# A change to a kernel

A Trainium2 kernel in raw Bass. Each change is traced through the code before it is run; then its result is given, and at the end why.

## The inputs

From the reference program:

~~~python
D_MODEL = 1024
BATCH = 1
SEQ = 512
DEPTH = 2
DEC_BATCH = 8
DEC_SEQ = 4
PAST_LEN = 4096
PAGE_SIZE = 128
MIX_WIDTH = D_MODEL
H_GLA = 4
DV_GLA = (MIX_WIDTH // 2) // H_GLA
DK_GLA = DV_GLA // 2
GATE_RANK = 16
GATE_TEMP = 16.0
H_RET = 4
DK_RET = (MIX_WIDTH // 2) // H_RET
DV_RET = DK_RET
D_FF = ((8 * D_MODEL // 3 + 127) // 128) * 128
CHUNK = 64
ROPE_BASE = 10000.0
EPS = 1e-6
PROJ_SIZES = (H_GLA * DK_GLA, H_GLA * DK_GLA, H_GLA * DV_GLA, H_GLA * DV_GLA, GATE_RANK,
              H_RET * DK_RET, H_RET * DK_RET, H_RET * DV_RET, H_RET * DV_RET)
PROJ_COLS = sum(PROJ_SIZES)
kernel_name = "hymba_gla_retnet_macaron_step"
_drawn_inputs = setup_inputs
def setup_inputs(seed: int = 0) -> dict:
    key = jax.random.key(seed)
    ks = jax.random.split(key, 16)
    f = jnp.float32
    nrm = lambda k, shape, s: jax.random.normal(k, shape, f) * s
    return {
        "x_prompt": nrm(ks[0], (BATCH, SEQ, D_MODEL), 1.0),
        "x_sample": nrm(ks[1], (DEC_BATCH, DEC_SEQ, D_MODEL), 1.0),
        "state_gla": nrm(ks[2], (DEPTH, DEC_BATCH, H_GLA, DK_GLA, DV_GLA), 2.0),
        "state_ret": nrm(ks[3], (DEPTH, DEC_BATCH, H_RET, DK_RET, DV_RET), 2.0),
        "norm_g": 1.0 + nrm(ks[4], (DEPTH, 6, D_MODEL), 0.05),
        "w1_gu": nrm(ks[5], (DEPTH, D_MODEL, 2 * D_FF), D_MODEL ** -0.5),
        "w1_down": nrm(ks[6], (DEPTH, D_FF, D_MODEL), D_FF ** -0.5),
        "w2_gu": nrm(ks[7], (DEPTH, D_MODEL, 2 * D_FF), D_MODEL ** -0.5),
        "w2_down": nrm(ks[8], (DEPTH, D_FF, D_MODEL), D_FF ** -0.5),
        "w_in": nrm(ks[9], (DEPTH, D_MODEL, PROJ_COLS), D_MODEL ** -0.5),
        "w_a2": nrm(ks[10], (DEPTH, GATE_RANK, H_GLA * DK_GLA), GATE_RANK ** -0.5),
        "b_a": nrm(ks[11], (DEPTH, H_GLA * DK_GLA), 0.1),
        "gn_gla": 1.0 + nrm(ks[12], (DEPTH, H_GLA * DV_GLA), 0.05),
        "gn_ret": 1.0 + nrm(ks[13], (DEPTH, H_RET * DV_RET), 0.05),
        "w_out": nrm(ks[14], (DEPTH, MIX_WIDTH, D_MODEL), MIX_WIDTH ** -0.5),
    }
def setup_inputs(seed=0):
    import zlib
    import numpy as np
    out = dict(_drawn_inputs(seed))
    spreads = {}
    factors = {}
    for name, (base, spread) in spreads.items():
        noise = np.random.default_rng([zlib.crc32(name.encode()), seed]).standard_normal(out[name].shape)
        drawn = base * np.exp(spread * noise) if base else spread * noise
        out[name] = __import__('jax').numpy.asarray(drawn.astype(out[name].dtype))
    for name, factor in factors.items():
        out[name] = (out[name] * factor).astype(out[name].dtype)
    return out
~~~

## The kernel

This version passes the check below. Parts that the changes do not touch are left out, as marked.

~~~python
from contextlib import ExitStack
import concourse.bass as bass
from concourse import mybir
F32 = mybir.dt.float32
F32R = mybir.dt.float32r
U8 = mybir.dt.uint8
ALU = mybir.AluOpType
ACT = mybir.ActivationFunctionType
AX = mybir.AxisListType
P = 128
EPS = 1e-6
LN_EXP = "natural_log_exp_and_others"
GATE_TEMP = 16.0
SPLIT_SLOTS = 4
UNITS = 4
UNIT_KT = 8
CH = 128
LEVELS = (64, 32, 16, 8, 4, 2, 1)
PLAIN_GROUPS = 3
TERM_INPUTS = (4, 5, 6, 0, 1, 2, 3)
C_ORDER = ("c11", "u2", "u3", "u4_c22", "c12", "c21")
class Signal:
    def __init__(self, sem, per_layer):
        self.sem, self.per = sem, per_layer
    def at(self, l, i):
        return l * self.per + (i + 1)
def const_layout(HR, T, TS, NS):
    cols, at = {}, 0
# ... lines 29 to 31 left out
        cols[name] = (at, at + n)
        at += n
    return cols, at
def trunk_kernel(nc, x_prompt, x_sample, state_gla, state_ret, norm_g, w1_gu, w1_down, w2_gu, w2_down,
                 w_in, w_a2, b_a, gn_gla, gn_ret, w_out, consts, masks,
                 y_prompt, y_sample, gla_p, ret_p, gla_s, ret_s, gammas):
    DEPTH, NS, HG, DKG, DV = state_gla.shape
    HR, DKR = state_ret.shape[2:4]
    TP, D = x_prompt.shape[1:]
    DS = x_sample.shape[1]
    TS = NS * DS
    T = TP + TS
    HALF = T // 2
    TA = 2 * CH
    TOK = (slice(0, TA), slice(TA, T))
    KD = D // P
    KP = KD // 2
    FF = w1_down.shape[1]
    KF = FF // P
    GR = w_a2.shape[1]
    NCH = TP // CH
    HA = HG + HR
    QT = HG * DKG // P
# ... lines 55 to 60 stand in the diff
    V_GLA = DEPTH * NN * KD
    V_RET = V_GLA + DEPTH * HG
    V_BA = V_RET + DEPTH * HR
# ... lines 64 to 74 left out
    DOWN_GROUPS, OUT_GROUPS = KD, KD // UNITS
    UP = (0, PLAIN_GROUPS + DOWN_GROUPS + len(IN_GROUPS) + OUT_GROUPS)
    DOWN = (UP[0] + PLAIN_GROUPS, UP[1] + PLAIN_GROUPS)
    WIN = DOWN[0] + DOWN_GROUPS
    WOUT = WIN + len(IN_GROUPS)
    GROUPS = DOWN[1] + DOWN_GROUPS
    NL = len(LEVELS)
    TILE0 = 2 * PLAIN_GROUPS
    NPAIR = KF - TILE0
    TH = T // 2
    KH = KD // 2
    NTERM = len(TERM_INPUTS)
    FIRST_HIGH = 4
    LATE = (NTERM - FIRST_HIGH) * KH
# ... lines 89 to 103 left out
    S = NCH
# ... lines 105 to 112 left out
    STATS_AT, SUMS_AT = (2, 2, 4), 3
# ... lines 114 to 119 left out
    with ExitStack() as ctx:
        def sb(name, shape, dt=F32):
            return ctx.enter_context(nc.sbuf_tensor(name, shape, dt))
        def sem(name):
            return ctx.enter_context(nc.semaphore(name))
        def sig(name, per_layer):
            return Signal(sem(name), per_layer)
        def overlay(*tensors):
            out = []
            with ExitStack() as place:
                for name, shape, dt in tensors:
                    out.append(place.enter_context(nc.sbuf_tensor(name, shape, dt)))
            return out
        x = sb("x", [P, KD, T])
        raw = sb("raw", [P, UNITS, UNIT_KT, P])
        w_hi = sb("w_hi", [P, SPLIT_SLOTS, UNIT_KT // 2, P], F32R)
        w_lo = sb("w_lo", [P, SPLIT_SLOTS, UNIT_KT // 2, P], F32R)
# ... lines 137 to 144 stand in the diff
        sq = sb("sq", [P, 2, T])
        tmp = sb("tmp", [P, 2, T])
# ... lines 147 to 152 stand in the diff
        xs_hi, xs_lo = overlay(("xs_hi", [P, KD, T], F32R), ("xs_lo", [P, KD, T], F32R))
        y, = overlay(("y", [P, KD, T], F32))
        _, held = overlay(("ahead_of_held", [P, KD * T], F32), ("held", [P, HELD, 2, P], F32R))
        ret_state, gla_state, v_gla_s, v_split, k_split = overlay(
            ("ret_state", [P, HR, NS, DV], F32), ("gla_state", [P, QT, NS, DV], F32),
            ("v_gla_s", [TS, HG, P], F32), ("v_split", [P, HA, P], F32R),
            ("k_split", [P, HR * P + QT * P], F32R))
# ... lines 160 to 165 stand in the diff
        _, t_2 = overlay(("ahead_of_t_2", [P, (LATE + TILE0) * T], F32), ("t_2", [P, KH, TH], F32))
        _, xn = overlay(("ahead_of_xn", [P, (KF + 9) * T], F32), ("xn", [P, 4, KH, TH], F32))
        _, first_t1 = overlay(("ahead_of_first_t1", [P, (KF + 17) * T], F32), ("first_t1", [P, 2, KH, TH], F32R))
        _, first_t3_hi = overlay(("ahead_of_first_t3", [P, (KF - 2) * T], F32), ("first_t3_hi", [P, KH, TH], F32R))
        _, first_t3_lo = overlay(("ahead_of_first_t3_lo", [P, (KF + 9) * T], F32), ("first_t3_lo", [P, KH, TH], F32R))
# ... lines 171 to 192 left out
        _, y_out, o_lo, o_hi = overlay(("ahead_of_v_t", [P, 7 * QT * T + QT * HALF], F32), ("y_out", [P, KD, T], F32),
                                       ("o_lo", [P, HA, T], F32R), ("o_hi", [P, HA, T], F32R))
        assert KD == HA == 2 * HR
        _, x_sq = overlay(("ahead_of_g_t", [P, (7 * QT + HA) * T + QT * HALF], F32), ("x_sq", [P, KD, T], F32))
        _, q_lvl = overlay(("ahead_of_g_t2", [P, (7 * QT + HA) * T + QT * HALF], F32), ("q_lvl", [P, QT, HALF], F32))
        _, w_third = overlay(("ahead_of_a_gla", [P, (7 * QT + 2 * HA + 2 * HR) * T + QT * HALF], F32),
                             ("w_third", [P, UNIT_KT, 2, P], F32R))
        _, w_fourth = overlay(("ahead_of_fourth", [P, 7 * QT * T + QT * HALF - 2 * UNIT_KT * P], F32),
# ... lines 201 to 207 left out
        ps = ctx.enter_context(nc.psum_tensor("ps", [P, 8, 512], F32))
        ps_row = ps.rearrange("p b c -> p (b c)")
        def pair(i):
            at = 2 * i * 512 + 512 - TA
# ... lines 212 to 217 stand in the diff
        def c(name, parts=P):
            a, b = cc[name]
# ... lines 220 to 225 stand in the diff
        cos, sin = c("cos"), c("sin")
        def gain(l, n, k):
            return vecs[:, bass.ds(l * (NN * KD) + (n * KD + k), 1)]
        def post_gain(l, q, k):
            return vecs[:, bass.ds(l * (NN * KD) + ((2 * q + 1) * KD + k), 1)]
# ... lines 231 to 234 left out
        raw_ready = [sem(f"raw_ready{i}") for i in range(UNITS)]
# ... lines 236 to 238 left out
        split_used = [sem(f"split_used{i}") for i in range(SPLIT_SLOTS)]
# ... lines 240 to 248 left out
        Y_AT = (0, KD + 1, 2 * KD + 3)
        y_sq, y_read = sig("y_sq", 3 * KD + 4), sig("y_read", 3 * KD + 4)
# ... lines 251 to 258 left out
        pair_loaded = [sem(f"pair_loaded{u}") for u in range(UNITS)]
        sum_ready, term_high, term_done = sig("sum_ready", 2 * NPAIR * 4), sig("term_high", 2 * NPAIR * NTERM), sig("term_done", 2 * NPAIR * NTERM)
        outer_ready, inner_ready = sig("outer_ready", 2 * (3 * NPAIR - 1)), sig("inner_ready", 2 * (4 * NPAIR + 1))
        t1_moved, t3_moved = sig("t1_moved", 2 * 2), sig("t3_moved", 2 * 2)
        kept_ready, c_ready = sig("kept_ready", 2 * NPAIR), sig("c_ready", 2 * NPAIR * len(C_ORDER))
# ... lines 264 to 269 stand in the diff
        swapped, rot_parts, rotated = sig("swapped", 2 * HR), sig("rot_parts", 2 * HR), sig("rotated", 2 * HR)
        silu_done = sig("silu_done", HA)
# ... lines 272 to 297 left out
        def wait(eng, signal, l, i):
            eng.wait_ge(signal.sem, signal.at(l, i))
        def split_slot(u, half):
            return 2 * (u % 2) + half
        def half_units(kt):
            return (0, 0, (kt + 1) // 2), (1, (kt + 1) // 2, kt // 2)
        UNIT_ORDER = tuple((u, half) for u in range(UNITS) for half in range(2))
        PAIR_ORDER = ((0, 0), (1, 0), (0, 1), (1, 1)) + UNIT_ORDER[4:]
        def wait_unit(eng, g, u):
            eng.wait_ge(split_used[split_slot(u, 1)], 2 * g + (u // 2 + 2))
# ... lines 308 to 322 left out
        def wait_done(eng, l, f, n, j):
            wait(eng, term_done, l, (f * NPAIR + n) * NTERM + j)
# ... lines 325 to 331 left out
        def wait_c(eng, l, f, n, which):
            wait(eng, c_ready, l, (f * NPAIR + n) * len(C_ORDER) + C_ORDER.index(which))
        def wait_slot(eng, l, f, n, j):
            if n:
                wait_done(eng, l, f, n - 1, j)
            elif j < SPLIT_SLOTS:
                eng.wait_ge(split_used[j], 2 * plain_end(l, f) + 1)
            elif (l, f) != (0, 0):
                wait_done(eng, l, f - 1, NPAIR - 1, j)
# ... lines 341 to 351 left out
        def xb_part(c_, part, n):
            if c_ == 0 and n < T1_MOVE + 1 + part:
                return first_t1[:, part]
# ... lines 355 to 360 stand in the diff
            wait_unit(eng, l * GROUPS + (WIN + (t - 1) // UNITS), (t - 1) % UNITS)
        def y_buf(q):
            return y_out if q == 1 else y
        held_ends = [sum(DOWN_KT[:u + 1]) * 2 * P for u in HELD_UNITS]
        needs = [min(n for n, end in enumerate(held_ends) if end >= min((k + 1) * T, held_ends[-1])) for k in range(KD)]
# ... lines 366 to 373 left out
        def weight_place(u, half, k0, n, keep, own=None):
            if own is not None:
                return own[:, k0:k0 + n, 0, :], own[:, k0:k0 + n, 1, :]
            if keep:
                at = sum(DOWN_KT[:u]) + k0
# ... lines 379 to 390 left out
        def _(sp):
            sp.dma_start(cst[:, :], consts[:, 0:TAB0]).then_inc(loaded, 16)
            for c_ in range(NCH // 2):
                sp.dma_start(x_tok[:, c_, :], x_prompt[0, c_ * P:(c_ + 1) * P, :]).then_inc(x_loaded[c_], 16)
            def unit(g, u, rows, kt):
                sp.wait_ge(split_ready[split_slot(u, 1)], 2 * g + (u // 2 + 1))
                sp.sem_inc(units_issued, 1)
                sp.dma_start(raw[:, u, 0:kt, :], rows.rearrange("(k p) m -> p k m", p=P)).then_inc(raw_ready[u], 16)
            def k_parts(g, w, l, cols, kts):
                k0 = 0
                for u in range(UNITS):
                    unit(g, u, w[l, k0 * P:(k0 + kts[u]) * P, cols], kts[u])
                    k0 += kts[u]
            def load_next(l, f, n, e, w_gu, w_down):
                u = 2 * (n % 2) + e
                if n < 2:
                    sp.wait_ge(split_ready[split_slot(u, 1)], 2 * plain_end(l, f) + (u // 2 + 1))
                elif e == 0:
                    wait_sum(sp, l, f, n - 2, SUM_ORDER[min(n - 2, 2)][3])
                    wait_term(sp, l, f, n - 2, 1)
                else:
                    wait_term(sp, l, f, n - 2, 6)
                if n < NPAIR:
                    col = (TILE0 + n) * P + e * FF
# ... lines 415 to 423 stand in the diff
                sp.dma_start(h_away[2 * l + f, :, t - AWAY0, :], low_away[:, :].bitcast(F32)).then_inc(sent_away, 16)
            def fetch(l, f, part):
                wait_done(sp, l, f, NPAIR - 1, part)
                t0, t1 = AWAY0 + part * KH, min(AWAY0 + (part + 1) * KH, AWAY1)
# ... lines 428 to 433 stand in the diff
                        unit(l * GROUPS + UP[f] + i, u, w_gu[l, :, bass.ds(i * (2 * P) + (u // 2 * P + u % 2 * FF), P)], KD)
                for n in range(2):
                    for e in range(2):
                        load_next(l, f, n, e, w_gu, w_down)
                load_next(l, f, 2, 0, w_gu, w_down)
                for n in range(NPAIR):
                    load_next(l, f, n + 2, 1, w_gu, w_down)
                    if AWAY0 <= TILE0 + n - 1 < AWAY1:
# ... lines 442 to 456 stand in the diff
                    for u in range(UNITS):
                        unit(l * GROUPS + (WIN + j), u, w_in[l, :, col + u * P:col + (u + 1) * P], KD)
                for j in range(OUT_GROUPS):
                    for u in range(UNITS):
                        unit(l * GROUPS + (WOUT + j), u, w_out[l, :, j * (UNITS * P) + u * P:j * (UNITS * P) + (u + 1) * P], KD)
                    if j == 0:
                        sp.wait_ge(in_read.sem, l * NIN + NIN)
# ... lines 464 to 471 left out
            sp.wait_ge(y_copied, 4)
            sp.dma_start(y_rows[:, 0:2, :], y_tok[:, 0:2, :]).then_inc(stored, 16)
            sp.wait_ge(y_copied, 6)
            sp.dma_start(y_rows[:, 2:4, 0:W], y_tok[:, 2:4, 0:W]).then_inc(stored, 16)
            sp.wait_ge(y_copied_dve, 2)
            sp.dma_start(y_rows[:, 2:4, W:2 * W], y_tok[:, 2:4, W:2 * W]).then_inc(stored, 16)
# ... lines 478 to 482 left out
        def _(pool):
# ... lines 484 to 486 left out
            def group(g, kts, order=UNIT_ORDER, keep=(), own={}):
                for i, (u, half) in enumerate(order):
                    _, k0, n = half_units(kts[u])[half]
                    hi, lo = weight_place(u, half, k0, n, u in keep, own.get(u))
                    pool.wait_ge(hi_split, g * (2 * UNITS) + (i + 1))
                    pool.tensor_tensor(lo, raw[:, u, k0:k0 + n, :], hi.bitcast(F32), ALU.subtract)\
                        .then_inc(split_ready[split_slot(u, half)], 1)
# ... lines 494 to 499 left out
            def mask_queries(l):
# ... lines 501 to 507 left out
                for n, src, dst in ((QT, q_dec, q_gla_s), (HR, q_r, q_ret_s)):
                    for b0, nb in ((0, NS - 1), (NS - 1, 1)):
                        t0, at, step_ = TP + b0 * DS, b0 * (TS + DS), (TS + DS if nb > 1 else DS)
# ... lines 511 to 520 left out
            for l in range(DEPTH):
                for f in range(2):
# ... lines 523 to 525 left out
                    for n, j in POOL_LOWS:
                        if j == 6 and n + 1 < NPAIR:
                            wait_sum(pool, l, f, n + 1, 1)
                        elif j == 6:
                            wait(pool, h_ready, l, f * KF + TILE0 + n - 1)
# ... lines 531 to 538 stand in the diff
                        pool.tensor_tensor(a_w[:, :, GR:2 * GR], a_raw[:, :, :], a_w[:, :, 0:GR].bitcast(F32),
                                           ALU.subtract).then_inc(a_split.sem, 1)
                        group(l * GROUPS + WIN, FULL_KT, own=THIRD_OWN)
                        with pool.Fori(1, len(IN_GROUPS)) as i:
                            group(l * GROUPS + WIN + i, FULL_KT)
# ... lines 544 to 548 left out
        def _(pe):
            for s in range(SPLIT_SLOTS):
                pe.sem_inc(split_used[s], 1)
            def wait_split(g, u, half):
                pe.wait_ge(split_ready[split_slot(u, half)], 2 * g + (u // 2 + 3))
# ... lines 554 to 559 left out
            def unit(g, u, kt, hi, lo, k0, bank, first, last, before_k=None, halves=(0, 1), turn=0):
                for half, h0, n in half_units(kt):
                    if half not in halves:
                        continue
                    s = split_slot(u, half)
                    wait_split(g, u, half)
                    for k in range(n):
                        if before_k:
                            before_k(k0 + h0 + k)
                        mm = products(w_hi[:, s, k, :], w_lo[:, s, k, :], hi, lo, k0 + h0 + k, bank, first and h0 + k == 0,
                                      last and h0 + k == kt - 1, turn=turn)
                    mm.then_inc(split_used[s], 1)
# ... lines 572 to 650 left out
            def ffn(l, f):
                g0 = l * GROUPS + UP[f]
# ... lines 653 to 657 left out
                unit(g0, 3, KD, xs_hi, xs_lo, 0, 6, True, True,
                     before_k=lambda k: pre_stats(l, 2 * f) if k == SUMS_AT else None)
                for i in range(1, PLAIN_GROUPS):
                    for par in range(2):
                        wait(pe, up_scaled, l, f * TILE0 + 2 * i + par - 2)
# ... lines 663 to 665 left out
                wait_c(pe, l, f, NPAIR - 1, "u4_c22")
                def wait_h(k):
                    if not AWAY0 <= k < AWAY1:
                        wait(pe, h_ready, l, f * KF + k)
                    elif (k - AWAY0) % KH == 0:
                        pe.wait_ge(fetched[(k - AWAY0) // KH], 16 * (2 * l + f + 1))
                def down_tile(m, par, before_k=None):
                    k0 = 0
                    for u in range(UNITS):
# ... lines 675 to 690 stand in the diff
                for a, order in ((0, (0, 1, 2, 3)), (1, (3, 0, 1, 2))):
                    for u in order:
                        for half, h0, n in half_units(DOWN_KT[u]):
                            s = split_slot(u, half)
# ... lines 695 to 697 left out
                            for k in range(n):
                                kx = starts[u] + h0 + k
                                mm = products(wh[:, k, :], wl[:, k, :], h_hi, h_lo, kx, 2, u == order[0] and h0 + k == 0,
                                              u == order[-1] and h0 + k == DOWN_KT[u] - 1, parts=(a,), turn=LATE)
                                if k == n - 1 and a == (0 if u in HELD_UNITS else 1):
                                    mm.then_inc(split_used[s], 1)
# ... lines 704 to 742 left out
            def level_scores(l, n):
# ... lines 744 to 749 left out
                for c_ in range(NCH):
                    for hh in range(QT):
                        at = (c_ * QT + hh) * (CH // 2)
# ... lines 753 to 1046 left out
        def _(act):
# ... lines 1048 to 1060 left out
            def split_high(g, u, kts, halves_of=(0, 1), keep=False, own=None):
                for half in halves_of:
                    if half == 0:
                        act.wait_ge(raw_ready[u], g * 16 + 16)
                    _, k0, n = half_units(kts[u])[half]
                    if not keep and own is None:
                        act.wait_ge(split_used[split_slot(u, half)], 2 * g + (u // 2 + 1))
                    hi, _ = weight_place(u, half, k0, n, keep, own)
                    act.activation(hi, raw[:, u, k0:k0 + n, :], ACT.Copy).then_inc(hi_split, 1)
# ... lines 1070 to 1124 left out
            def xb_split(l, f, c_):
                if c_ in (4, 5):
                    wait(act, xn_ready, l, f * KD + (KH - 1 if c_ == 4 else KD - 1))
                else:
                    if c_ != 2:
                        wait(act, t_ready, l, f * 4 + {6: 2, 0: 1, 1: 3, 3: 4}[c_] - 1)
                    if c_ in (2, 3):
                        act.wait_ge(split_used[SPLIT_SLOTS - 1], 2 * plain_end(l, f) + 1)
                act.activation(xb_part(c_, 0, 0), xb_source(c_), ACT.Copy).then_inc(xb_high.sem, 1)
            def move_part(l, f, n):
                if n in (T3_MOVE, T3_MOVE + 1):
                    act.wait_ge(xb_ready.sem, xb_ready.at(l, f * NTERM + 4))
                    act.activation(xb[:, 1, n - T3_MOVE], xb_part(1, n - T3_MOVE, 0), ACT.Copy).then_inc(t3_moved.sem, 1)
                elif n in (T1_MOVE, T1_MOVE + 1):
                    act.wait_ge(xb_ready.sem, xb_ready.at(l, f * NTERM + 3))
                    act.activation(xb[:, 0, n - T1_MOVE], xb_part(0, n - T1_MOVE, 0), ACT.Copy).then_inc(t1_moved.sem, 1)
            def keep(l, f, n):
# ... lines 1142 to 1146 left out
                act.activation(kept, ps[:, 0, 0:TH], ACT.Copy).then_inc(kept_ready.sem, 1)
            def silu_pair(l, f, n):
                wait_c(act, l, f, n, "c12")
                act.activation(tmp[:, 0, :], tmp[:, 0, :], ACT.Silu).then_inc(pair_silu.sem, 1)
            def pair_high(l, f, n):
                wait(act, h_made, l, f * NPAIR + n)
# ... lines 1153 to 1159 stand in the diff
                    term_split(l, f, n, 6)
                    pair_high(l, f, n - 1)
# ... lines 1162 to 1177 left out
            def up(l, f):
# ... lines 1179 to 1196 left out
                    term_split(l, f, 0, j)
                for n in range(NPAIR):
# ... lines 1199 to 1205 stand in the diff
                g = first_group(l + q // 2, (q + 1) % 3)
                for u, half in units:
                    split_high(g, u, FULL_KT, (half,))
            def split_before(l, q, g0, m):
# ... lines 1210 to 1214 left out
            def split_behind(l, q, g0, m):
                if q != 1:
                    split_high(g0 + m + 1, 1, DOWN_KT, (1,), keep=(m + 2 == KD))
                    split_high(g0 + m + 1, 2, DOWN_KT, keep=(m + 2 == KD))
                    split_high(g0 + m + 1, 3, DOWN_KT)
                elif m + 2 < KD - 1:
                    split_high(g0 + (m + 2) // UNITS, (m + 2) % UNITS, FULL_KT, own=w_third if m + 2 == KD - 2 else None)
# ... lines 1222 to 1242 stand in the diff
                        after_tile(l, m)
                if q == 1:
                    first_units(l, q, UNIT_ORDER[0:2])
                    wait(act, out_part_done, l, 0)
                    evict(l, q, KD - 2, TOK[0])
# ... lines 1248 to 1266 left out
                last = q == 2 and l == DEPTH - 1
# ... lines 1268 to 1446 left out
        def _(dve):
# ... lines 1448 to 1616 left out
            def up(l, f):
# ... lines 1618 to 1650 left out
                for n in range(NPAIR):
                    pair_window(l, f, n)
# ... lines 1653 to 1658 stand in the diff
                wait(dve, y_sq, l, Y_AT[q] + m)
                if m > 1:
                    wait(dve, acc_step, l, q * (KD - 2) + m - 2)
                cols = TOK[0] if q == 1 and m == KD - 2 else slice(0, T)
                dve.tensor_tensor(acc[:, cols], sq[:, 0, :] if m == 1 else acc[:, cols], sq[:, m % 2, cols], ALU.add)\
                   .then_inc(acc_step.sem, 1)
            def residual(l, q, pre=None):
# ... lines 1666 to 1668 left out
                for a in range(2):
# ... lines 1670 to 1675 left out
                    def add_y(j):
                        wait(dve, y_scaled, l, (2 * q + a) * KP + j)
                        xj = x[:, 2 * j:2 * j + 2, TOK[a]]
                        dve.tensor_tensor(xj, xj, y_buf(q)[:, 2 * j:2 * j + 2, TOK[a]], ALU.add).then_inc(x_ready.sem, 1)
# ... lines 1680 to 1706 left out
            def rotate(l, n):
                buf, scale = (q_r, 1.0) if n < HR else (k_r, DKR ** -0.5)
# ... lines 1709 to 1909 left out
            def update_sample_state(l, i):
# ... lines 1911 to 1913 left out
                if h < HG:
                    rows, q = slice(h % 2 * DKG, (h % 2 + 1) * DKG), h // 2
# ... lines 1916 to 1961 left out
                    o = dve.tensor_copy(cst[i * TS:(i + 1) * TS, cc[name][0]:cc[name][1]], c(name, TS))
            o.then_inc(tables_spread, 1)
# ... lines 1964 to 1971 stand in the diff
                        wait(dve, pre_ready, l, 1)
                        dve.wait_ge(tables_loaded, 16 * l + 16)
# ... lines 1974 to 2045 left out
                for m in range(KD):
                    add_squares(l, 1, m)
                    for i in DELTAS_BEHIND.get(m, ()) if m > 1 else ():
                        update_sample_state(l, i)
                        if i + 2 < HA:
# ... lines 2051 to 2058 stand in the diff
                dve.tensor_copy(y_tok[:, c_, W:2 * W], ps[:, 2 * c_ + 1, :]).then_inc(y_copied_dve, 1)
            dve.wait_ge(y_turned, 5)
            dve.tensor_copy(y_tok[0:TS, NCH, W:2 * W], ps[0:TS, 2, :]).then_inc(y_copied_dve, 1)
# ... lines 2062 to 2065 left out
def _tables(np, HR, DKR, TP, NS, DS):
    TS = NS * DS
    T = TP + TS
    cols, n = const_layout(HR, T, TS, NS)
# ... lines 2070 to 2075 left out
    half = DKR // 2
# ... lines 2077 to 2103 left out
    return tab, np.concatenate(parts, 1).astype(np.float32), [float(g) for g in gam]
def kernel(**inputs):
# ... lines 2106 to 2112 left out
    DEPTH, NS, HG, DKG, DV = given["state_gla"].shape
    HR, DKR = given["state_ret"].shape[2:4]
    B, TP, D = given["x_prompt"].shape
    DS = given["x_sample"].shape[1]
# ... lines 2117 to 2127 left out
~~~

## The check

Each version is built for the chip and then run in the instruction-level simulator with its race detector on. The run must end, and the outputs must be finite and agree with the reference within bounds. A version can fail by a data race, a semaphore race, a deadlock, NaN or inf, wrong values, a read of memory that it has not written, or a refusal by the build. The simulator fills memory that was never written with NaN and refuses most reads of bytes that still belong to an earlier tile.

## Change 1, to the kernel above

~~~diff
--- before.py
+++ after.py
@@ -55,6 +55,13 @@
     NN = norm_g.shape[1]
     DOWN_KT = [(KF + UNITS - 1 - u) // UNITS for u in range(UNITS)]
     FULL_KT = [KD] * UNITS
+    KPAIRS, ROW_PAIRS = 3, 3
+    BK = 2 * KPAIRS
+    BLOCK_KT = [(KF - BK) // UNITS] * UNITS
+    BLOCK_ROWS = 2 * ROW_PAIRS
+    DOWN_ORDER, DOWN_HIGHS = (0, 2, 3, 1, 5, 4, 6), (0, 1, 3, 2, 4, 5, 6)
+    DOWN_BANK, DOWN_SUM_BANK = {0: 4, 2: 5, 4: 6, 3: 7}, {1: 4, 2: 5, 3: 6, 4: 7}
+    BLOCK_BEHIND = (UNITS, 2, 2)
     HELD_UNITS = (0, 1, 2)
     HELD = sum(DOWN_KT[u] for u in HELD_UNITS)
     cc, _ = const_layout(HR, T, TS, NS)
@@ -137,8 +144,10 @@
         TAB0 = cc["cos"][0]
         cst = sb("cst", [P, TAB0])
         late_hi, late_lo = overlay(("late_hi", [P, 2, KH, P], F32R), ("late_lo", [P, 3, KH, P], F32R))
+        dt_last, down_u2 = overlay(("dt_last", [P, 2, 4, T // 2], F32R), ("down_u2", [P, T // 2], F32))
         tab = sb("tab", [P, consts.shape[1] - TAB0])
         msk = sb("msk", [P, masks.shape[1]], U8)
+        down_lo1, = overlay(("down_lo1", [P, KPAIRS, P], F32R))
         rstd_pre = sb("rstd_pre", [P, T])
         acc = sb("acc", [P, T])
         low_away, = overlay(("low_away", [P, T], F32R))
@@ -147,6 +156,7 @@
         vecs = sb("vecs", [P, NV])
         chunk_decay = sb("chunk_decay", [P, QT, NCH + NS])
         last_hi, = overlay(("last_hi", [P, KH, P], F32R))
+        down_hi5, down_lo0 = overlay(("down_hi5", [P, KPAIRS, P], F32R), ("down_lo0", [P, KPAIRS, P], F32R))
         s_gla = sb("s_gla", [P, 2, 2, QT, DV])
         a_raw = sb("a_raw", [P, KD, GR])
         a_w = sb("a_w", [P, KD, 2 * GR], F32R)
@@ -160,6 +170,8 @@
         _, v_spread, k_spread = overlay(
             ("ahead_of_spread", [P, (HR + QT) * NS * DV + HG * P], F32), ("v_spread", [P, HA, P], F32),
             ("k_spread", [P, HR + QT, P], F32))
+        _, down_his = overlay(("ahead_of_down_his", [P, 4 * T], F32), ("down_his", [P, 5, KPAIRS, P], F32R))
+        _, dt_first = overlay(("ahead_of_dt_first", [P, KD * T], F32), ("dt_first", [P, 2, 2, 4, TH], F32R))
         xb, = overlay(("xb", [P, NTERM, 2, KH, TH], F32R))
         sb("xs_place", [P, 2 * KD * T])
         h_lo, h_hi = overlay(("h_lo", [P, KF, T], F32R), ("h_hi", [P, KF, T], F32R))
@@ -212,6 +224,12 @@
             return ps_row[:, at:at + T]
         def bank_part(bank, a):
             return ps[:, bank, 512 - TA:512] if a == 0 else ps[:, bank + 1, 0:T - TA]
+        def row_half(p, a):
+            return ps[:, 2 * p, 512 - TH:512] if a == 0 else ps[:, 2 * p + 1, 0:TH]
+        def row_pair(p):
+            at = 2 * p * 512 + 512 - TH
+            return ps_row[:, at:at + T]
+        HALVES = (slice(0, TH), slice(TH, T))
         ROOM = 512 - (T - TA)
         STATS_PLACE = ((slice(0, TA), ps[:, 0, 0:TA]), (slice(TA, TA + ROOM), ps[:, 1, T - TA:512]),
                        (slice(TA + ROOM, T), ps[:, 3, T - TA:T - TA + T - TA - ROOM]))
@@ -220,6 +238,28 @@
             return tab[0:parts, a - TAB0:b - TAB0] if a >= TAB0 else cst[0:parts, a:b]
         term_hi = [w_hi[:, j] for j in range(SPLIT_SLOTS)] + [late_hi[:, 0], late_hi[:, 1], last_hi[:, :, :]]
         term_lo = [w_lo[:, j] for j in range(SPLIT_SLOTS)] + [late_lo[:, j] for j in range(NTERM - SPLIT_SLOTS)]
+        down_hi = [down_his[:, j] for j in range(5)] + [down_hi5[:, :, :], down_his[:, 0]]
+        down_lo = [down_lo0[:, :, :], down_lo1[:, :, :], w_lo[:, 0:KPAIRS, 2, :], w_lo[:, 0:KPAIRS, 3, :],
+                   w_hi[:, 0:KPAIRS, 2, :], w_hi[:, 0:KPAIRS, 3, :], down_lo0[:, :, :]]
+        DT_AT = {3: 0, 4: 1, 6: 2, 2: 3}
+        def dt_part(kp, part):
+            return dt_first[:, kp, part] if kp < 2 else dt_last[:, part]
+        def dt_source(kp):
+            buf = tmp[:, :, :] if kp == 0 else y[:, 2 * kp - 2:2 * kp, :]
+            return buf.rearrange("p k (h t) -> p (k h) t", h=2)
+        def down_raw(k, e):
+            return raw[:, 0:KPAIRS, BLOCK_KT[0] + 2 * k + e, :]
+        def down_sum_place(i):
+            return ps[:, DOWN_SUM_BANK[i], 0:KPAIRS * P].rearrange("p (k m) -> p k m", k=KPAIRS)
+        def down_source(j):
+            if j in (0, 1, 6):
+                return {0: down_raw(0, 0), 1: down_raw(1, 0), 6: down_raw(1, 1)}[j]
+            return down_sum_place({3: 1, 2: 2, 4: 3, 5: 4}[j])
+        def down_input(j, kp, part):
+            if j in DT_AT:
+                return dt_part(kp, part)[:, DT_AT[j], :]
+            k, cols = 2 * kp + (j != 0), HALVES[j == 5]
+            return (h_hi[:, k, cols], h_lo[:, (k + LATE) % KF, cols])[part]
         kept, u_2, u_3 = rstd_pre[:, 0:TH], acc[:, 0:TH], acc[:, TH:T]
         h_away = nc.dram_tensor("h_away", [2 * DEPTH, P, NAWAY, T], F32).ap()
         ident, ones, eps = c("ident"), c("ones"), c("eps")
@@ -264,6 +304,12 @@
         pair_silu, h_made = sig("pair_silu", 2 * NPAIR), sig("h_made", 2 * NPAIR)
         sent_away, fetched = sem("sent_away"), [sem(f"fetched{i}") for i in range(3)]
         hh_ready, h_ready = sig("hh_ready", 2 * KF), sig("h_ready", 2 * KF)
+        down_loaded = [sem(f"down_loaded{i}") for i in range(KPAIRS)]
+        dt_step, dt_high, dt_low = sig("dt_step", 2 * 5 * KPAIRS), sig("dt_high", 2 * KPAIRS), sig("dt_low", 2 * KPAIRS)
+        down_sum, down_high = sig("down_sum", 2 * 4 * ROW_PAIRS), sig("down_high", 2 * NTERM * ROW_PAIRS)
+        down_low, down_done = sig("down_low", 2 * NTERM * ROW_PAIRS), sig("down_done", 2 * NTERM * ROW_PAIRS)
+        down_kept, combined = sig("down_kept", 2 * ROW_PAIRS), sig("combined", 2 * 4 * ROW_PAIRS)
+        row_added = sig("row_added", 2 * BLOCK_ROWS)
         in_read = sig("in_read", NIN)
         z_ready, z_abs, z_min = sig("z_ready", 1), sig("z_abs", 1), sig("z_min", 1)
         z_exp, z_ln, log_gate, b_ready = sig("z_exp", 1), sig("z_ln", 1), sig("log_gate", 1), sig("b_ready", 1)
@@ -355,6 +401,8 @@
             if c_ == 1 and n < T3_MOVE + 1 + part:
                 return (first_t3_hi, first_t3_lo)[part][:, :, :]
             return xb[:, c_, part]
+        def down_at(f, r, j, order):
+            return (f * ROW_PAIRS + r) * NTERM + order.index(j)
         def wait_away(eng, l, f, t):
             eng.wait_ge(sent_away, 16 * ((2 * l + f) * NAWAY + t - AWAY0 + 1))
         def wait_in_tile(eng, l, t):
@@ -415,9 +463,9 @@
                     sp.dma_start(raw[:, u, :, :], w_gu[l, :, col:col + P].rearrange("(k p) m -> p k m", p=P))\
                         .then_inc(pair_loaded[u], 16)
                 else:
-                    k0 = sum(DOWN_KT[:u])
-                    sp.dma_start(raw[:, u, 0:DOWN_KT[u], :],
-                                 w_down[l, k0 * P:(k0 + DOWN_KT[u]) * P, 0:P].rearrange("(k p) m -> p k m", p=P))\
+                    k0 = BK + sum(BLOCK_KT[:u])
+                    sp.dma_start(raw[:, u, 0:BLOCK_KT[u], :],
+                                 w_down[l, k0 * P:(k0 + BLOCK_KT[u]) * P, 0:P].rearrange("(k p) m -> p k m", p=P))\
                         .then_inc(raw_ready[u], 16)
             def send_away(l, f, t):
                 wait(sp, h_ready, l, f * KF + t)
@@ -428,6 +476,13 @@
                 wait_away(sp, l, f, t1 - 1)
                 sp.dma_start(h_lo[:, t0 - AWAY0:t1 - AWAY0, :].bitcast(F32), h_away[2 * l + f, :, t0 - AWAY0:t1 - AWAY0, :])\
                     .then_inc(fetched[part], 16)
+            def down_blocks(l, f, r, w_down):
+                if r:
+                    sp.wait_ge(down_low.sem, down_low.at(l, down_at(f, r - 1, 6, DOWN_HIGHS)))
+                for kp in range(KPAIRS):
+                    rows = w_down[l, 2 * kp * P:(2 * kp + 2) * P, 2 * r * P:(2 * r + 2) * P]
+                    sp.dma_start(raw[:, kp, BLOCK_KT[kp]:BLOCK_KT[kp] + 4, :].rearrange("p (k r) m -> p k (r m)", k=2),
+                                 rows.rearrange("(k p) m -> p k m", p=P)).then_inc(down_loaded[kp], 16)
             def ffn(l, f, w_gu, w_down):
                 with sp.Fori(0, PLAIN_GROUPS) as i:
                     for u in range(UNITS):
@@ -442,15 +497,23 @@
                         send_away(l, f, TILE0 + n - 1)
                     if n + 3 < NPAIR + 2:
                         load_next(l, f, n + 3, 0, w_gu, w_down)
+                down_blocks(l, f, 0, w_down)
                 for part in range(3):
                     fetch(l, f, part)
-                with sp.Fori(1, DOWN_GROUPS // 2) as m:
-                    k_parts(l * GROUPS + DOWN[f] + m, w_down, l, bass.ds(m * P, P), DOWN_KT)
+                for m in range(1, BLOCK_ROWS):
+                    for u in range(UNITS):
+                        k0 = BK + sum(BLOCK_KT[:u])
+                        unit(l * GROUPS + DOWN[f] + m, u, w_down[l, k0 * P:(k0 + BLOCK_KT[u]) * P, m * P:(m + 1) * P],
+                             BLOCK_KT[u])
+                    if m % 2 and m + 1 < BLOCK_ROWS:
+                        down_blocks(l, f, (m + 1) // 2, w_down)
+                sp.wait_ge(down_low.sem, down_low.at(l, down_at(f, ROW_PAIRS - 1, 6, DOWN_HIGHS)))
+                k_parts(l * GROUPS + DOWN[f] + KD - 2, w_down, l, slice((KD - 2) * P, (KD - 1) * P), DOWN_KT)
                 if f == 0:
-                    wait_done(sp, l, f, NPAIR - 1, 6)
+                    sp.wait_ge(down_done.sem, down_done.at(l, down_at(f, ROW_PAIRS - 1, 6, DOWN_ORDER)))
+                    sp.wait_ge(combined.sem, combined.at(l, (f * ROW_PAIRS + ROW_PAIRS - 1) * 4 + 3))
                     sp.dma_start(tab[:, :], consts[:, TAB0:]).then_inc(tables_loaded, 16)
-                with sp.Fori(DOWN_GROUPS // 2, DOWN_GROUPS) as m:
-                    k_parts(l * GROUPS + DOWN[f] + m, w_down, l, bass.ds(m * P, P), DOWN_KT)
+                k_parts(l * GROUPS + DOWN[f] + KD - 1, w_down, l, slice((KD - 1) * P, KD * P), DOWN_KT)
             for l in range(DEPTH):
                 ffn(l, 0, w1_gu, w1_down)
                 for j, (_, col) in enumerate(IN_GROUPS):
@@ -531,8 +594,9 @@
                         elif (n, j) == (1, 0):
                             wait(pool, h_ready, l, f * KF + TILE0 - 1)
                         term_low(l, f, n, j)
-                    with pool.Fori(0, DOWN_GROUPS - 1) as i:
-                        group(l * GROUPS + DOWN[f] + i, DOWN_KT)
+                    with pool.Fori(0, BLOCK_ROWS) as i:
+                        group(l * GROUPS + DOWN[f] + i, BLOCK_KT)
+                    group(l * GROUPS + DOWN[f] + KD - 2, DOWN_KT)
                     group(l * GROUPS + DOWN[f] + KD - 1, DOWN_KT, keep=HELD_UNITS)
                     if f == 0:
                         wait(pool, a_high, l, 0)
@@ -675,16 +739,52 @@
                         unit(l * GROUPS + DOWN[f] + m, u, DOWN_KT[u], h_hi, h_lo, k0, 2 * par, u == 0, u == UNITS - 1,
                              before_k=before_k, turn=LATE)
                         k0 += DOWN_KT[u]
-                down_tile(0, 0, before_k=wait_h)
-                down_tile(1, 1)
-                with pe.Fori(1, DOWN_GROUPS // 2 - 1) as i:
-                    for par in range(2):
-                        pe.wait_ge(y_read.sem, l * y_read.per + i * 2 + (Y_AT[2 * f] + par - 1))
-                        down_tile(i * 2 + par, par)
+                for r in range(ROW_PAIRS):
+                    for e in range(2):
+                        m = 2 * r + e
+                        if r:
+                            wait(pe, y_read, l, Y_AT[2 * f] + m - 2)
+                        for u in range(UNITS):
+                            if e and u == BLOCK_BEHIND[r]:
+                                down_terms(l, f, r)
+                            row_unit(l, f, m, u, wait_h if m == 0 else None)
+                    if BLOCK_BEHIND[r] == UNITS:
+                        down_terms(l, f, r)
                 wait(pe, y_read, l, Y_AT[2 * f] + KD - 4)
                 down_tile(KD - 2, 0)
                 wait(pe, y_read, l, Y_AT[2 * f] + KD - 3)
                 last_down_tile(l, f)
+            def row_unit(l, f, m, u, before_k=None):
+                g, p = l * GROUPS + DOWN[f] + m, m % 2
+                for half, h0, n in half_units(BLOCK_KT[u]):
+                    s = split_slot(u, half)
+                    wait_split(g, u, half)
+                    for k in range(h0, h0 + n):
+                        kx = BK + sum(BLOCK_KT[:u]) + k
+                        if before_k:
+                            before_k(kx)
+                        first, last = kx == BK, kx == KF - 1
+                        for i, (w, v, kv) in enumerate(((w_hi, h_hi, kx), (w_hi, h_lo, (kx + LATE) % KF), (w_lo, h_hi, kx))):
+                            for a in range(2):
+                                ends = last and i == 2 and p == 1 and (a == 1 or BLOCK_BEHIND[m // 2] < UNITS)
+                                mm = pe.matmul(row_half(p, a), w[:, s, k - h0, :], v[:, kv, HALVES[a]],
+                                               start=(first and i == 0), stop=ends)
+                    mm.then_inc(split_used[s], 1)
+            def down_terms(l, f, r):
+                if r == 0:
+                    pe.wait_ge(dt_low.sem, dt_low.at(l, f * KPAIRS + KPAIRS - 1))
+                pe.wait_ge(down_low.sem, down_low.at(l, down_at(f, r, 5, DOWN_HIGHS)))
+                for j in DOWN_ORDER:
+                    if j == 6:
+                        pe.wait_ge(down_low.sem, down_low.at(l, down_at(f, r, 6, DOWN_HIGHS)))
+                    own = j in DOWN_BANK
+                    out = ps[:, DOWN_BANK[j], 0:TH] if own else {1: row_half(0, 0), 5: row_half(0, 1), 6: row_half(1, 0)}[j]
+                    ends = own or j != 6 or BLOCK_BEHIND[r] == UNITS
+                    for kp in range(KPAIRS):
+                        for i, (w, part) in enumerate(((down_hi, 0), (down_hi, 1), (down_lo, 0))):
+                            mm = pe.matmul(out, w[j][:, kp, :], down_input(j, kp, part),
+                                           start=(own and kp == 0 and i == 0), stop=(ends and kp == KPAIRS - 1 and i == 2))
+                    mm.then_inc(down_done.sem, 1)
             def last_down_tile(l, f):
                 g = l * GROUPS + DOWN[f] + KD - 1
                 starts = [sum(DOWN_KT[:u]) for u in range(UNITS)]
@@ -1153,7 +1253,7 @@
                 act.activation(h_hi[:, TILE0 + n, :], tmp[:, 1, :], ACT.Copy).then_inc(hh_ready.sem, 1)
             def down_split(l, f, u, half):
                 wait_done(act, l, f, NPAIR - 1, split_slot(u, half))
-                split_high(l * GROUPS + DOWN[f], u, DOWN_KT, (half,))
+                split_high(l * GROUPS + DOWN[f], u, BLOCK_KT, (half,))
             def pair_window(l, f, n):
                 more = n + 1 < NPAIR
                 if n:
@@ -1199,7 +1299,7 @@
                     pair_window(l, f, n)
                 pair_high(l, f, NPAIR - 1)
                 for u in (2, 3):
-                    split_high(l * GROUPS + DOWN[f], u, DOWN_KT)
+                    split_high(l * GROUPS + DOWN[f], u, BLOCK_KT)
             def first_units(l, q, units):
                 if q == 2 and l == DEPTH - 1:
                     return
@@ -1222,21 +1322,65 @@
                 elif m + 2 < KD:
                     split_high(g0 + (m + 2) // UNITS, (m + 2) % UNITS, FULL_KT, (1,), own=w_fourth)
             def evict(l, q, m, cols=slice(0, T)):
-                tile = pair((2 if q == 1 else 0) + m % 2)[:, cols]
+                tile = row_pair(m % 2) if q != 1 and m < BLOCK_ROWS else pair((2 if q == 1 else 0) + m % 2)[:, cols]
                 if m >= 2:
                     wait(act, acc_step, l, q * (KD - 2) + max(m - 2, 1) - 1)
                 act.activation(sq[:, m % 2, cols], tile, ACT.Square).then_inc(y_sq.sem, 1)
                 act.activation(y_buf(q)[:, m, cols], tile, ACT.Copy, scale=post_gain(l, q, m))\
                     .then_inc(y_read.sem, 1)
+            def down_term_high(l, f, r, j):
+                if j in (0, 1, 6):
+                    for kp in range(KPAIRS):
+                        act.wait_ge(down_loaded[kp], 16 * ((2 * l + f) * ROW_PAIRS + r + 1))
+                else:
+                    act.wait_ge(down_sum.sem, down_sum.at(l, (f * ROW_PAIRS + r) * 4 + (3, 2, 4, 5).index(j)))
+                if j == 6:
+                    act.wait_ge(down_done.sem, down_done.at(l, down_at(f, r, 0, DOWN_ORDER)))
+                act.activation(down_hi[j], down_source(j), ACT.Copy).then_inc(down_high.sem, 1)
+            def down_keep(l, f, r):
+                act.wait_ge(down_done.sem, down_done.at(l, down_at(f, r, 0, DOWN_ORDER)))
+                act.activation(tmp[:, 0, 0:TH], ps[:, DOWN_BANK[0], 0:TH], ACT.Copy).then_inc(down_kept.sem, 1)
+            def row_evict(l, q, m):
+                act.wait_ge(row_added.sem, row_added.at(l, q // 2 * BLOCK_ROWS + m))
+                evict(l, q, m)
+            def block_rows(l, q, g0):
+                f = q // 2
+                for kp in range(KPAIRS):
+                    act.wait_ge(dt_step.sem, dt_step.at(l, (f * KPAIRS + kp) * 5 + 4))
+                    act.activation(dt_part(kp, 0), dt_source(kp), ACT.Copy).then_inc(dt_high.sem, 1)
+                for r in range(ROW_PAIRS):
+                    if r:
+                        for u in (2, 3):
+                            split_high(g0 + 2 * r, u, BLOCK_KT)
+                    for j in DOWN_HIGHS[0:NTERM - 1]:
+                        down_term_high(l, f, r, j)
+                    for u in range(UNITS):
+                        split_high(g0 + 2 * r + 1, u, BLOCK_KT)
+                    if r == 0:
+                        for u in (0, 1):
+                            split_high(g0 + 2, u, BLOCK_KT)
+                    down_keep(l, f, r)
+                    down_term_high(l, f, r, 6)
+                    row_evict(l, q, 2 * r)
+                    if r == 1:
+                        for u in (0, 1):
+                            split_high(g0 + 4, u, BLOCK_KT)
+                    if r + 1 < ROW_PAIRS:
+                        row_evict(l, q, 2 * r + 1)
             def post_norm(l, q, g0, last_unit, after_tile=None):
                 if q != 1:
                     act.preload_act_table_set(LN_EXP)
                 if q == 0:
                     act.wait_ge(a_loaded, l * 16 + 16)
                     act.activation(a_w[:, :, 0:GR], a_raw[:, :, :], ACT.Copy).then_inc(a_high.sem, 1)
-                for m in range(KD - 1 if q != 1 else KD - 2):
+                if q != 1:
+                    block_rows(l, q, g0)
+                for m in range(0 if q == 1 else BLOCK_ROWS - 1, KD - 1 if q != 1 else KD - 2):
                     split_before(l, q, g0, m)
-                    wait_unit(act, *last_unit(g0, m))
+                    if q != 1 and m < BLOCK_ROWS:
+                        act.wait_ge(row_added.sem, row_added.at(l, q // 2 * BLOCK_ROWS + m))
+                    else:
+                        wait_unit(act, *last_unit(g0, m))
                     evict(l, q, m)
                     split_behind(l, q, g0, m)
                     if after_tile:
@@ -1653,6 +1797,90 @@
                 take_c(l, f, NPAIR - 1, "c21")
                 pair_product(l, f, NPAIR - 1)
                 pair_low(l, f, NPAIR - 1)
+            def input_blocks(l, f, kp):
+                at, x4 = (f * KPAIRS + kp) * 5, dt_source(kp)
+                k = 2 * kp
+                wait(dve, h_ready, l, f * KF + KF - 1)
+                dve.tensor_tensor(x4.rearrange("p (k h) t -> p k h t", k=2),
+                                  h_hi[:, k:k + 2, :].bitcast(F32).rearrange("p k (h t) -> p k h t", h=2),
+                                  h_lo[:, k + LATE:k + LATE + 2, :].bitcast(F32).rearrange("p k (h t) -> p k h t", h=2),
+                                  ALU.add).then_inc(dt_step.sem, 1)
+                dve.wait_ge(dt_step.sem, dt_step.at(l, at))
+                dve.tensor_tensor(x4[:, 0, :], x4[:, 1, :], x4[:, 0, :], ALU.subtract).then_inc(dt_step.sem, 1)
+                dve.wait_ge(dt_step.sem, dt_step.at(l, at + 1))
+                dve.tensor_tensor(x4[:, 1, :], x4[:, 3, :], x4[:, 1, :], ALU.subtract).then_inc(dt_step.sem, 1)
+                dve.wait_ge(dt_step.sem, dt_step.at(l, at + 2))
+                dve.tensor_tensor(x4[:, 3, :], x4[:, 3, :], x4[:, 0, :], ALU.subtract).then_inc(dt_step.sem, 1)
+                dve.wait_ge(dt_step.sem, dt_step.at(l, at + 3))
+                dve.tensor_tensor(x4[:, 2, :], x4[:, 2, :], x4[:, 3, :], ALU.subtract).then_inc(dt_step.sem, 1)
+            def input_low(l, f, kp):
+                dve.wait_ge(dt_high.sem, dt_high.at(l, f * KPAIRS + kp))
+                dve.tensor_tensor(dt_part(kp, 1), dt_source(kp), dt_part(kp, 0).bitcast(F32), ALU.subtract)\
+                   .then_inc(dt_low.sem, 1)
+            def down_sums(l, f, r):
+                at = (f * ROW_PAIRS + r) * 4
+                for kp in range(KPAIRS):
+                    dve.wait_ge(down_loaded[kp], 16 * ((2 * l + f) * ROW_PAIRS + r + 1))
+                if r:
+                    dve.wait_ge(combined.sem, combined.at(l, (f * ROW_PAIRS + r) * 4 - 1))
+                else:
+                    wait_c(dve, l, f, NPAIR - 1, "c21")
+                dve.tensor_tensor(down_sum_place(1), down_raw(0, 1), down_raw(1, 1), ALU.add).then_inc(down_sum.sem, 1)
+                dve.wait_ge(down_sum.sem, down_sum.at(l, at))
+                dve.tensor_tensor(down_sum_place(2), down_sum_place(1), down_raw(0, 0), ALU.subtract).then_inc(down_sum.sem, 1)
+                dve.tensor_tensor(down_sum_place(3), down_raw(0, 0), down_raw(0, 1), ALU.subtract).then_inc(down_sum.sem, 1)
+                dve.wait_ge(down_sum.sem, down_sum.at(l, at + 1))
+                dve.tensor_tensor(down_sum_place(4), down_raw(1, 0), down_sum_place(2), ALU.subtract).then_inc(down_sum.sem, 1)
+            def down_term_low(l, f, r, j):
+                dve.wait_ge(down_high.sem, down_high.at(l, down_at(f, r, j, DOWN_HIGHS)))
+                dve.tensor_tensor(down_lo[j], down_source(j), down_hi[j].bitcast(F32), ALU.subtract).then_inc(down_low.sem, 1)
+            def combine_rows(l, f, r):
+                at = (f * ROW_PAIRS + r) * 4
+                def wait_term_done(j):
+                    dve.wait_ge(down_done.sem, down_done.at(l, down_at(f, r, j, DOWN_ORDER)))
+                dve.wait_ge(down_kept.sem, down_kept.at(l, f * ROW_PAIRS + r))
+                wait_term_done(2)
+                dve.tensor_tensor(down_u2[:, :], ps[:, DOWN_BANK[2], 0:TH], tmp[:, 0, 0:TH], ALU.add).then_inc(combined.sem, 1)
+                wait_term_done(3)
+                dve.wait_ge(combined.sem, combined.at(l, at))
+                dve.tensor_tensor(tmp[:, 0, TH:T], ps[:, DOWN_BANK[3], 0:TH], down_u2[:, :], ALU.add).then_inc(combined.sem, 1)
+                down_term_low(l, f, r, 6)
+                wait_term_done(5)
+                dve.wait_ge(combined.sem, combined.at(l, at + 1))
+                dve.tensor_tensor(row_pair(0), row_pair(0), tmp[:, 0, :], ALU.add).then_inc(row_added.sem, 1)
+                wait_term_done(4)
+                if r:
+                    dve.wait_ge(row_added.sem, row_added.at(l, f * BLOCK_ROWS + 2 * r - 1))
+                dve.tensor_tensor(tmp[:, 1, 0:TH], ps[:, DOWN_BANK[4], 0:TH], down_u2[:, :], ALU.add).then_inc(combined.sem, 1)
+                dve.wait_ge(combined.sem, combined.at(l, at + 2))
+                dve.tensor_tensor(tmp[:, 1, TH:T], ps[:, DOWN_BANK[3], 0:TH], tmp[:, 1, 0:TH], ALU.add)\
+                   .then_inc(combined.sem, 1)
+            def add_second_row(l, f, r):
+                dve.wait_ge(down_done.sem, down_done.at(l, down_at(f, r, 6, DOWN_ORDER)))
+                wait_unit(dve, l * GROUPS + DOWN[f] + 2 * r + 1, UNITS - 1)
+                dve.wait_ge(combined.sem, combined.at(l, (f * ROW_PAIRS + r) * 4 + 3))
+                dve.tensor_tensor(row_pair(1), row_pair(1), tmp[:, 1, :], ALU.add).then_inc(row_added.sem, 1)
+            def down(l, f):
+                q = 2 * f
+                input_blocks(l, f, 0)
+                input_blocks(l, f, 1)
+                input_low(l, f, 0)
+                input_blocks(l, f, 2)
+                input_low(l, f, 1)
+                down_sums(l, f, 0)
+                input_low(l, f, 2)
+                for r in range(ROW_PAIRS):
+                    for j in DOWN_HIGHS[0:NTERM - 1]:
+                        down_term_low(l, f, r, j)
+                    if r:
+                        add_squares(l, q, 2 * r - 1)
+                    combine_rows(l, f, r)
+                    add_squares(l, q, 2 * r)
+                    add_second_row(l, f, r)
+                    if r + 1 < ROW_PAIRS:
+                        down_sums(l, f, r + 1)
+                for m in range(BLOCK_ROWS - 1, KD):
+                    add_squares(l, q, m)
             def add_squares(l, q, m):
                 if m == 0 or m == KD - 1:
                     return
@@ -1964,8 +2192,7 @@
             dve.wait_ge(tables_spread, 1)
             for l in range(DEPTH):
                 up(l, 0)
-                for m in range(KD):
-                    add_squares(l, 0, m)
+                down(l, 0)
                 residual(l, 0, pre=(l, 1))
                 for t in IN_ORDER:
                     if t == IN_ORDER[0]:
@@ -2051,8 +2278,7 @@
                             mask_values(l, i + 2)
                 residual(l, 1, pre=(l, 2))
                 up(l, 1)
-                for m in range(KD):
-                    add_squares(l, 2, m)
+                down(l, 1)
                 residual(l, 2, pre=(l + 1, 0) if l + 1 < DEPTH else None)
             dve.wait_ge(y_turned, 4)
             for c_ in range(NCH // 2, NCH):
~~~

### Trace

**Step 1. The hunks in order.**
- Constants: KF=22, KD=8, T=544, TH=272, LATE=12, NPAIR=16. KPAIRS=ROW_PAIRS=3, BK=6, BLOCK_KT=[4,4,4,4], BLOCK_ROWS=6, DOWN_KT=[6,6,5,5].
- Overlays: `dt_last`/`down_u2` over the tab place, `down_lo1` over `rstd_pre`, `down_hi5`/`down_lo0`, `down_his` at 4T, `dt_first` at 8T.
- Helpers: `row_half`, `row_pair` (banks 0 to 3), sums and own products in banks 4 to 7, blocks in raw columns 4 to 7.
- Semaphores: `down_loaded`, `dt_*`, `down_sum/high/low/done/kept`, `combined`, `row_added`.
- SP: `load_next` takes BLOCK_KT, `down_blocks` is added, the row loop is unrolled, the tab reload has new waits.
- Pool: six BLOCK_KT groups, then KD-2, then KD-1.
- PE: `row_unit` and `down_terms`.
- ACT: `down_split`, `evict`, `block_rows`, `post_norm`.
- DVE: `down(l, f)` replaces the `add_squares` loop.

**Step 2. Is the seven-product algebra right?** `rows` lands as `raw[:, kp, 4+2k+e]`, so `down_raw(k, e)` has input tile k and output row e. The sums are S1=A21+A22, S2=S1-A11, S3=A11-A21, S4=A12-S2. The inputs leave `x4` as T1, T3, -T4, T2, which matches `DT_AT = {3: 0, 4: 1, 6: 2, 2: 3}`. The second row gets U3 and U3+P5, plus the negated product in `row_half(1, 0)`. The first row gets P1 and U4. All four outputs agree with Winograd's form.

**Step 3. Bounds and operands.** `row_half(0, 0)` is bank 0, columns 240 to 511, and `row_half(0, 1)` is bank 1, columns 0 to 271, so each matmul stays in one bank. Each sum takes 384 columns. Every DVE operation has at most one PSUM input, for example `down_sum_place(1), down_raw(0, 0)`. PSUM writes are fp32. These are legal.

**Step 4. Does `down_lo` in `w_hi`/`w_lo` position 2 collide with the KD-2 split (halves of 3)?** `half_units(4)` gives halves of 2, so positions 2 and 3 are spare during block rows. For group 6, unit 0, ACT waits for `split_used` at 2g+1, which includes row 5's unit 2. With BLOCK_BEHIND[2]=2, PE issues `down_terms` before that unit, and the Trainium skill's TensorE page states that matmuls start and complete in program order. That wait closes it.

**Step 5. `dt_first` against `held`.** Both span 8T to 16T: 17*256 = 4352 words = 8T. The printed held splits, `keep=(m + 2 == KD)`, come at m=6, behind ACT's `row_added` wait for m=5. DVE raises that count after `down_done` of j=6, r=2. The body of `split_before` is left out, so its own keep condition is not printed.

**Step 6. The tab reload.** `late_hi` and `late_lo` take 2560 words and `dt_last` plus `down_u2` take 2448, so the new pair reaches no further. The reload waits for j=6 of r=2 and the last `combined`, after the last reads of `dt_last` and `down_u2`.

**Step 7. Can ACT and DVE meet in a sum bank?** ACT reads bank 4 for j=3 once `down_sum` has its first count. DVE reads the same bank for S2 after the same count. Nothing printed separates these two reads, and the Trainium skill's PSUM page says that reads by two engines of one bank and quadrant collide too. The overlap is possible, depending on timing. Both are reads, and whether the race detector counts a pair of reads is not shown. This stays open as a risk.

**Step 8. SP's order for the first row pair.** With `down_blocks(l, f, 0, w_down)` and the three fetches behind it, the loop runs:
- m=1: four `unit` loads for group g0+1. Then `m % 2 and m + 1 < BLOCK_ROWS` is true, so `down_blocks(l, f, 1, w_down)` runs.
- With r=1 it first executes `sp.wait_ge(down_low.sem, down_low.at(l, down_at(f, r - 1, 6, DOWN_HIGHS)))`. For l=f=0, `down_at` is 6, so the value is 7.
- m=2: the loads of group g0+2 follow that wait on the same queue.

So group g0+2 cannot be loaded until the seventh `down_low` of r=0.

**Step 9. Who makes the seventh `down_low`?** DVE's loop over `DOWN_HIGHS[0:NTERM - 1]` gives six. The seventh is `down_term_low(l, f, r, 6)` inside `combine_rows`. Ahead of it is a wait for `down_kept` of r=0, and it waits itself for `down_high` at index 6, value 7. Both increments come only from ACT, in `down_keep` and `down_term_high(l, f, r, 6)`.

**Step 10. ACT's order for r=0 in `block_rows`.**
- Six highs (j=0,1,3,2,4,5) bring `down_high` to 6.
- `split_high(g0 + 1, u, BLOCK_KT)` runs for four units. Their loads were issued at m=1.
- `if r == 0: for u in (0, 1): split_high(g0 + 2, u, BLOCK_KT)`.
- Only after these come `down_keep(l, f, r)` and `down_term_high(l, f, r, 6)`.

The g0+2 split begins with `act.wait_ge(raw_ready[u], g * 16 + 16)` for half 0. For l=f=0, DOWN[0]=3, so g=5 and the value is 96.

**Step 11. Could `raw_ready[0]` reach 96 some other way?** Plain groups 0, 1, 2 give 48, `load_next` at n=16 gives 64, and m=1 gives 80. Pair loads increment `pair_loaded`, and blocks increment `down_loaded`. The next increment is m=2's load, behind SP's wait of step 8. No other printed load supplies it.

**Step 12. The cycle.** ACT waits for m=2's raw data. SP waits for the seventh `down_low`. DVE waits for `down_kept` and the seventh `down_high`, which ACT has yet to issue. PE can finish row 1 and the first six products, then waits for the seventh `down_low` at j=6. No timing breaks the cycle.

**Step 13. The same question at r=1.** `split_high(g0 + 4, u, BLOCK_KT)` comes after `down_term_high(l, f, r, 6)` and `row_evict(l, q, 2 * r)`. DVE can therefore make the low that SP needs before loading m=4. That trip is sound, and only r=0 has the inverted order.

**Step 14. Weighing.** The circular wait occurs in the first down projection of layer 0 on every schedule. The bank meeting of step 7 is only possible and depends on how reads are judged. The algebra, space and slot reuse close where printed. The forecast is a deadlock among ACT, SP and DVE, with PE held behind them.

Verdict before the run: it deadlocks (chance of passing: 3 in 100).

### Result

The version failed with a data race.

~~~text
PsumBankConflict: PSUM bank conflict (core 0): Activation READ(ps) and the earlier DVE READ(ps) both use PSUM bank 4, partitions 0-31, and nothing orders them: the earlier instruction is DVE instruction #355 and engine Activation is only synchronized with DVE instructions through #354.
Prior Instruction I-26435 : DVE TensorTensor wait:S[down_sum]>=1 out=[dt.float32@ps_set+2560:[[4096, 128], [1, 384]]] in=[dt.float32@ps_set+2048:[[4096, 128], [1, 384]], dt.float32@raw_set+512:[[4096, 128], [1024, 3], [1, 128]]] op=AluOpType.subtract  update:S[down_sum]++1
Current Instruction I-21677 : ACT Activation wait:S[down_sum]>=1 out=[dt.float32r@down_his_set+1152:[[1920, 128], [1, 384]]] in=[dt.float32@ps_set+2048:[[4096, 128], [1, 384]], 0, 1, 0] func=ActivationFunctionType.Copy  update:S[down_high]++1
~~~

## Trying a fix

Step 7 found it: DVE #355 forms S2 from bank 4 while the j=3 copy, synchronized through #354, reads it. The j=2 copy and S4 repeat this in bank 5. Also mended: steps 8-12's cycle, and `y[:, 4]` overwriting `down_his[:, 0]` under j=6.

~~~diff
--- before.py
+++ after.py
@@ -1334,5 +1334,5 @@
                         act.wait_ge(down_loaded[kp], 16 * ((2 * l + f) * ROW_PAIRS + r + 1))
                 else:
-                    act.wait_ge(down_sum.sem, down_sum.at(l, (f * ROW_PAIRS + r) * 4 + (3, 2, 4, 5).index(j)))
+                    act.wait_ge(down_sum.sem, down_sum.at(l, (f * ROW_PAIRS + r) * 4 + (1 if j == 3 else 3)))
                 if j == 6:
                     act.wait_ge(down_done.sem, down_done.at(l, down_at(f, r, 0, DOWN_ORDER)))
@@ -1357,14 +1357,12 @@
                     for u in range(UNITS):
                         split_high(g0 + 2 * r + 1, u, BLOCK_KT)
-                    if r == 0:
-                        for u in (0, 1):
-                            split_high(g0 + 2, u, BLOCK_KT)
                     down_keep(l, f, r)
                     down_term_high(l, f, r, 6)
+                    if r == ROW_PAIRS - 1:
+                        act.wait_ge(down_done.sem, down_done.at(l, down_at(f, r, 6, DOWN_ORDER)))
                     row_evict(l, q, 2 * r)
-                    if r == 1:
+                    if r + 1 < ROW_PAIRS:
                         for u in (0, 1):
-                            split_high(g0 + 4, u, BLOCK_KT)
-                    if r + 1 < ROW_PAIRS:
+                            split_high(g0 + 2 * r + 2, u, BLOCK_KT)
                         row_evict(l, q, 2 * r + 1)
             def post_norm(l, q, g0, last_unit, after_tile=None):
~~~

Count 2 puts the j=3 copy behind S2; count 4 puts the later copies behind S4. Moving the g0+2 splits behind j=6's high breaks the SP cycle and keeps Pool's split order. The j=6 completion wait protects `down_his[:, 0]` from row 4's eviction; PE needs nothing later from ACT to reach it. Space is unchanged. The remaining risk is an overlap or bank use resting on left-out lines, so a pass is likely but not certain. Chance of passing: 77 in 100.

The patched version passed the check.

The pass bears out the patch as a whole: no read pair was refused and the run ended. No run tested a hunk alone, so neither the circular wait nor the overwritten operand is proven by a run, and the patched version was not run on a chip. The waits cure the fault. The patch gives up the early copies of j=3 and j=2, the early splits of row 2, and row 4's eviction beside term 6.

## Why change 1 failed

The deciding rule comes from the Trainium skill's PSUM page, and the check applies it: two engines that access one bank and quadrant at the same time collide, reads against reads included. Before the change the down projection had no such sums in PSUM for ACT to copy, so these lines did not exist.

A chip would be harmed whenever the reads overlap: that page measured such a pair of reads raising `PSUM_COLLISION`, mostly with wrong data. The failing version was not run on a chip.

The trace in hindsight. The forecast was wrong. Step 7 found the exact pair but left it open: "whether the race detector counts a pair of reads is not shown". The page it cited includes reads, and the detector asks for an order, not for a likely timing. Step 14 then demoted the pair as "only possible". ACT's program shows the rank: in `block_rows`, the j=3 high comes before `split_high(g0 + 2, u, BLOCK_KT)`, so the race is met before the deadlock.

The cycle of steps 8 to 12 recounts correctly (`raw_ready[0]` stops at 80, 96 is needed), but the failing run stopped before it. The patched version lacks it: ACT makes the seventh high before it splits row 2.

Step 5 never compared `down_his` with `y`. From their common start, `y[:, 4]` covers words 2176 to 2719 and `down_his[:, 0]` covers 2176 to 2559. In the failing version, `row_evict` of m=4 needs term 5 done, while PE may still read term 6. The patched version waits for term 6 there. So step 14's "The algebra, space and slot reuse close where printed" claimed too much, for these overlays are printed.

To carry over. When two of the engines PE, ACT and DVE access one PSUM bank and quadrant, at the same bytes or at others, check that something orders the two accesses, also where both are reads. A shared wait on the producer's count orders neither read against the other.
